# A change to a kernel

A Trainium2 kernel in raw Bass. Each change is traced through the code before it is run; then its result is given, and at the end why.

## The inputs

From the reference program:

~~~python
D_MODEL = 1024
BATCH = 1
SEQ = 256
DEPTH = 2
CHUNK = 64
PLE_DIM = 256
RMS_EPS = 1e-6
LRU_WIDTH = D_MODEL // 2
LRU_BLOCKS = 8
LRU_BLOCK = LRU_WIDTH // LRU_BLOCKS
CONV_WIDTH = 4
LRU_C = 8.0
ATT_HEADS = 8
ATT_HEAD_DIM = 64
ATT_WIDTH = ATT_HEADS * ATT_HEAD_DIM
IDX_HEADS = 8
IDX_DIM = 64
MAX_TOP_K = 256
Q_BLOCK = 128
N_BUCKETS = 32
MAX_DISTANCE = 128
EV_SPLIT = (LRU_WIDTH, LRU_WIDTH, ATT_WIDTH, ATT_WIDTH, ATT_WIDTH, IDX_HEADS * IDX_DIM, IDX_DIM, IDX_HEADS)
EV_IN = LRU_WIDTH * 2 + ATT_WIDTH * 3 + IDX_HEADS * IDX_DIM + IDX_DIM + IDX_HEADS
EV_OUT = LRU_WIDTH + ATT_WIDTH
RET_HEADS = 8
RET_QK_DIM = D_MODEL // RET_HEADS
RET_V_DIM = 2 * D_MODEL // RET_HEADS
RET_QK_WIDTH = RET_HEADS * RET_QK_DIM
RET_V_WIDTH = RET_HEADS * RET_V_DIM
OD_SPLIT = (RET_QK_WIDTH, RET_QK_WIDTH, RET_V_WIDTH, RET_V_WIDTH)
OD_IN = 2 * RET_QK_WIDTH + 2 * RET_V_WIDTH
ROPE_BASE = 10000.0
GN_EPS = 1e-5
N_GROUPS = 4
EXPERTS_PER_GROUP = 8
TOP_K_EXPERTS = 2
~~~

The reference program's inputs, by name, type and shape:

~~~text
x: float32 [1, 256, 1024]
p: float32 [2, 1, 256, 256]
rel_bias: float32 [32, 8]
mix_norm_g: float32 [2, 1024]
ffn_norm_g: float32 [2, 1024]
ple_norm_g: float32 [2, 1024]
ev_w_in: float32 [1, 1024, 3144]
ev_conv_w: float32 [1, 4, 512]
ev_conv_b: float32 [1, 512]
ev_lru_wa: float32 [1, 8, 64, 64]
ev_lru_ba: float32 [1, 512]
ev_lru_wx: float32 [1, 8, 64, 64]
ev_lru_bx: float32 [1, 512]
ev_lru_lambda: float32 [1, 512]
ev_q_norm_g: float32 [1, 64]
ev_k_norm_g: float32 [1, 64]
ev_w_out: float32 [1, 1024, 1024]
od_w_in: float32 [1, 1024, 6144]
od_gn_g: float32 [1, 2048]
od_w_out: float32 [1, 2048, 1024]
moe_w_group: float32 [2, 1024, 4]
moe_w_expert: float32 [2, 1024, 32]
moe_w_gate: float32 [2, 32, 1024, 512]
moe_w_up: float32 [2, 32, 1024, 512]
moe_w_down: float32 [2, 32, 512, 1024]
ple_w_up: float32 [2, 256, 1024]
ple_w_gate: float32 [2, 1024, 1024]
~~~

## The kernel

This version passes the check below. Parts that the changes do not touch are left out, as marked.

~~~python
from contextlib import ExitStack
import concourse.bass as bass
from concourse import mybir
ALU = mybir.AluOpType
ACT = mybir.ActivationFunctionType
F32 = mybir.dt.float32
I32 = mybir.dt.int32
BF16 = mybir.dt.bfloat16
AX = mybir.AxisListType.X
ds = bass.ds
P = 128
D = 1024
KD = D // P
S = 256
NT = S // P
BLK = 512
SLOT = KD * BLK
RING = 6
NSLOT = 10
DEPTH = 3
SPARE = RING
EARLY = 4
TAIL = NSLOT * SLOT + 2336
NH = 8
HD = 64
CH = 64
TOPK = 64
TOP = 2
NE = 32
LAST = NE - 1
NG = 4
EPG = NE // NG
FF = 512
KF = FF // P
PAIRS = 2 * S
TOK = 32
UNITS = S // TOK
QUARTERS = 4
QD = D // QUARTERS
VD = 256
EPS = 1e-6
GN_EPS = 1e-5
GELU_C = 0.7978845608028654
BANKS = 8
VECS = 82
KEPT = 4 * P + PAIRS + 2 * NE + EPG + NH + VECS
REL0 = S - 1
MASK = -1.0e30
TAKEN = -3.0e38
OUTSIDE = -1.0e38
class Loads:
    def __init__(self):
        even = [("iq", 0), ("q", 1), ("xa", 2), ("k", 3), ("ga", 4), ("v", 5), ("out0", 0), ("out1", 1)]
        odd = [("gate0_0", 7), ("gate0_1", 9), ("rq0", 0), ("rq1", 1), ("rk0", 2), ("rk1", 3), ("rv0", 4), ("rv1", 5),
               ("rv2", 0), ("rv3", 1), ("rg0", 2), ("rg1", 3), ("rg2", 4), ("rg3", 5)]
        odd += [(f"rout{c}", c) for c in range(4)]
        self.plain = [even, odd, [("gate1_0", 7), ("gate1_1", 2)]]
        self.at, self.turn, used = {}, {}, [0] * (NSLOT + 1)
        for name, slot in sum(self.plain, [("up0", NSLOT), ("up1", NSLOT)]):
            used[slot] += not name.startswith("gate")
            self.at[name], self.turn[name] = slot, used[slot]
GATE, UP, DOWN = range(3)
AHEAD = (GATE, DEPTH)
LENT = (UP, DEPTH)
EXPERT_SLOTS = [[[2, 3, 4], [5, 9, 8], [0, 7, 1]], [[4, 5, 9], [8, 0, 1], [7, 2, 3]]]
def ring_turn(kind, e):
    return e % DEPTH if kind != GATE or e < DEPTH else (e - 1) % DEPTH
def earlier(l, kind, j):
    apart = DEPTH if kind == GATE else LAST
    return l * sum(ring_turn(kind, e) == j for e in range(NE) if e != apart)
ROTATED = ("rq0", "rq1", "rk0", "rk1")
PRODUCTS = "a", "c", "b", "d", "a2", "b2", "c2"
HALF = KD // 2
SEVEN = ("rk0", "rk1", "rv0", "rv1", "rv2", "rv3")
LAST_BANKS = {"last_b": "yT3_0", "last_d": "yT3_1", "last_c": "gain1"}
GATE_LAG, BACK_LAG = 2, 4
HEAD_STEPS = NH + BACK_LAG
# ... lines 78 to 82 left out
    after = lambda l: [f"{w}{l}_{t}{i}" for t in range(2) for w in ("hT", "gate") for i in range(2)]
# ... lines 84 to 117 left out
    bank, turn, used = {}, {}, [0] * BANKS
# ... lines 119 to 131 left out
        bank[name], turn[name] = b, used[b]
    return bank, turn
def trunk(nc, x, ple_norm_g, ev_w_in, ev_w_out, od_w_in, od_w_out, moe_w_gate, moe_w_up, moe_w_down, ple_w_up,
          ple_w_gate, l_kept, l_bias, l_index, l_lru, l_route, l_p, c_rope, c_decay, out):
    loads = Loads()
    JOBS = pe_jobs()
    assert len(set(JOBS)) == len(JOBS)
    BANK, TURN = banks_of(JOBS)
    bias_scratch = nc.dram_tensor("bias_scratch", (NH, BLK), F32).ap()
    bias_copies = nc.dram_tensor("bias_copies", (P, NH * BLK), F32).ap()
    with ExitStack() as ctx:
        def sb(name, shape, dt=F32):
            return ctx.enter_context(nc.sbuf_tensor(name, shape, dt))
        def sem(name):
            return ctx.enter_context(nc.semaphore(name))
# ... lines 147 to 155 left out
        ident, before, ones, headmean = (cmain[:, i * P:(i + 1) * P] for i in range(4))
# ... lines 157 to 181 left out
        ps = ctx.enter_context(nc.psum_tensor("ps", [P, BANKS, 512], F32))
        def view(off, *dims, base=arena):
            n = 1
            for d in dims:
                n *= d
            assert base is not arena or off + n <= 18720, off + n
            v = base[:, off:off + n]
            names = "abcd"[:len(dims)]
            if len(dims) == 1:
                return v
            return v.rearrange(f"p ({' '.join(names)}) -> p {' '.join(names)}", **dict(zip(names, dims)))
        xT2 = xT[:, :, :].rearrange("p k s -> p (k s)")
        lent = h[:, :, :].rearrange("p t d -> p (t d)").rearrange("p (k n) -> p k n", k=KD // 2)
        def held(i, k, cols):
            return big[:, i * SLOT:i * SLOT + k * cols].rearrange("p (k n) -> p k n", k=k)
        def slot(name, k, cols):
            return held(loads.at[name], k, cols)
        R = 0
# ... lines 200 to 237 left out
        def out_quarters():
            return [held(loads.at[f"rout{2 + i}"], HALF, D)[:, :, BLK * j:BLK * j + BLK] for i in range(2) for j in range(2)]
# ... lines 240 to 261 left out
        shareT = view(o, S); o += 256
        yb = view(o, QD); o += 256
        landed = [sem(f"landed{i}") for i in range(NSLOT + 1)]
        weights_landed = [[sem(f"{w}_landed{j}") for w in ("gate", "up", "down")] for j in range(DEPTH)]
# ... lines 266 to 295 left out
        usq_ready, uroot_ready = sem("usq_ready"), sem("uroot_ready")
        ya_ready = sem("ya_ready")
        max_ready, exp_ready, probs_ready = sem("max_ready"), sem("exp_ready"), sem("probs_ready")
        h_ready = sem("h_ready")
        rlog_ready, rexp_ready = sem("rlog_ready"), sem("rexp_ready")
        assign_ready = sem("assign_ready")
        info_ready, rk_ready, wgt_ready = sem("info_ready"), sem("rk_ready"), sem("wgt_ready")
        dgain_ready = sem("dgain_ready")
        apart_ready, pick_begun, pick_ready = sem("apart_ready"), sem("pick_begun"), sem("pick_ready")
        first_pick = sem("first_pick")
        weigh_begun, share_ready = sem("weigh_begun"), sem("share_ready")
        picked_full, gu_full, share_full, y_full = (sem("picked_full"), sem("gu_full"), sem("share_full"), sem("y_full"))
        tanh_done, share_taken, y_taken = sem("tanh_done"), sem("share_taken"), sem("y_taken")
        xturn_done, xe_ready, gated_done, hid_done, hidT_ready = (sem("xturn_done"), sem("xe_ready"), sem("gated_done"),
                                                                  sem("hid_done"), sem("hidT_ready"))
        combined = sem("combined")
        ple_scaled = sem("ple_scaled")
        sig_ready, sig_used = sem("sig_ready"), sem("sig_used")
        rot_parts, rot_ready = sem("rot_parts"), sem("rot_ready")
        inner_ready = sem("inner_ready")
        out_sums_ready, out_tiles_ready, out_parts_used = sem("out_sums_ready"), sem("out_tiles_ready"), sem("out_parts_used")
        sums_ready, tiles_ready, values_ready = sem("sums_ready"), sem("tiles_ready"), sem("values_ready")
        gn_ready, gn_root = sem("gn_ready"), sem("gn_root")
        gtanh_ready, gtanh_used, ret_y_ready = sem("gtanh_ready"), sem("gtanh_used"), sem("ret_y_ready")
        ro_ready = sem("ro_ready")
        def bank(name):
            return ps[:, BANK[name], :]
        def full(eng, name):
            eng.wait_ge(bank_full[BANK[name]], TURN[name])
        def emptied(name, ins):
            ins.then_inc(bank_free[BANK[name]], 1)
        def taken(eng, name):
            eng.wait_ge(bank_free[BANK[name]], TURN[name])
        def units(l, e):
            return UNITS * (NE * l + 1) + e * UNITS
        def pick_units(l, e):
            return UNITS * (NE + 1) * l + e * UNITS
        def done(l, e):
            return UNITS * NE * l + e * UNITS
        class Steps:
            def __init__(self, eng, sem):
                self.eng, self.sem, self.n = eng, sem, 0
            def __call__(self, ins):
                self.n += 1
                ins.then_inc(self.sem, 1)
            def sync(self):
                self.eng.wait_ge(self.sem, self.n)
        def bc(ap, axis, shape):
            return ap.unsqueeze(axis).to_broadcast(shape)
        even = ev_w_in[0].rearrange("(k p) n -> p k n", p=P)
        oddw = od_w_in[0].rearrange("(k p) n -> p k n", p=P)
        COL = {"xa": 0, "ga": 512, "q": 1024, "k": 1536, "v": 2048, "iq": 2560}
# ... lines 348 to 350 left out
        RELEASE = {"iq": "iq1", "q": "q1", "xa": "xa1", "k": "k1", "ga": "ga1", "v": "v1", "out1": "out_11",
# ... lines 352 to 356 left out
        def product_of(m, t):
            return rkraw[:, t, :] if m < 2 else rv[:, t, (m - 2) * 512:(m - 1) * 512]
        def quarters(m):
            w = held(loads.at[SEVEN[m]], KD, BLK)
            return [w[:, HALF * i:HALF * i + HALF, VD * j:VD * j + VD] for i in range(2) for j in range(2)]
        BLOCK_READ = {"out0": 1, "rout0": 2, "rout1": 3}
        block = ctx.enter_context(nc.Block())
        @block.sync
        def _(sync):
# ... lines 366 to 383 left out
            def read_by(name):
                if name in BLOCK_READ:
                    sync.wait_ge(block_read, BLOCK_READ[name])
                else:
                    full(sync, RELEASE[name])
            def expert_read(l, kind, e):
                sync.wait_ge(y_full if kind == DOWN else gu_full, units(l, e) + UNITS)
            def slot_free(i):
                if i in holder:
                    how, *what = holder[i]
                    how(*what)
            def plain(name):
                i = loads.at[name]
                slot_free(i)
                dst, src = source(name)
                if name.startswith("gate"):
                    for n in range(2):
                        sync.dma_start(dst[:, 2 * n:2 * n + 2, :], src[:, 2 * n:2 * n + 2, :]).then_inc(
                            gate_piece_landed[2 * int(name[6]) + n], 16)
                else:
                    sync.dma_start(dst, src).then_inc(landed[i], 16)
                holder[i] = read_by, name
            def expert(l, kind, e, j):
                w = (eg, eu, ed)[kind][l]
                dst = held(EXPERT_SLOTS[l][j][kind], *((KF, D) if kind == DOWN else (KD, BLK)))
                sync.dma_start(dst.unsqueeze(1), w[:, ds(e, 1), :, :]).then_inc(weights_landed[j][kind], 16)
            def last_halves(l, kind):
                k = (KF if kind == DOWN else KD) // 2
                dst = held(EXPERT_SLOTS[l][LAST % DEPTH][kind], *((KF, D) if kind == DOWN else (KD, BLK)))
                for i in range(2):
                    sync.dma_start(dst[:, i * k:(i + 1) * k, :], (eg, eu, ed)[kind][l][:, LAST, i * k:(i + 1) * k, :]).then_inc(
                        half_landed[kind - 1][i], 16)
            def arena_free(l):
                if l:
                    full(sync, "yT3_1")
                else:
                    taken(sync, "logit1_3")
# ... lines 421 to 437 left out
            for l in range(2):
# ... lines 439 to 459 left out
                sync.dma_start(held(SPARE, KD, BLK), eg[l][:, AHEAD[1], :, :]).then_inc(spare_landed, 16)
                sync.wait_ge(h_seeded, QUARTERS * (l + 1))
                sync.dma_start(lent, eu[l][:, LENT[1], 0:KD // 2, :]).then_inc(lent_landed, 16)
                full(sync, f"up{l}_11")
# ... lines 464 to 495 left out
        def _(pe):
            next_job = [0]
            def begin(name):
                j = next_job[0]
                assert JOBS[j] == name, (JOBS[j], name)
                next_job[0] += 1
                if TURN[name] > 1:
                    pe.wait_ge(bank_free[BANK[name]], TURN[name] - 1)
                return bank(name)
            def end(name, ins):
                ins.then_inc(bank_full[BANK[name]], 1)
            def arrived(name):
                pe.wait_ge(landed[loads.at[name]], 16 * loads.turn[name])
                return name
            def transposes(name, sources, base=0):
                b = begin(name)
                for i, src in enumerate(sources):
                    ins = nc.tensor.transpose(b[:, i * P:(i + 1) * P], src, ident)
                end(name, ins)
            def features(names, w, rhs):
                for half, name in enumerate(names):
                    b = begin(name)
                    for i in range(2):
                        m = 2 * half + i
                        for k in range(KD):
                            ins = nc.tensor.matmul(b[:, i * S:(i + 1) * S], w[:, k, m * P:(m + 1) * P], rhs[:, k, :],
                                                   start=k == 0, stop=k == KD - 1)
                    end(name, ins)
            def tokens(names, w, first=0):
                for t, name in enumerate(names, first):
                    b = begin(name)
                    for k in range(KD):
                        ins = nc.tensor.matmul(b, xT[:, k, t * P:(t + 1) * P], w[:, k, :], start=k == 0,
                                               stop=k == KD - 1)
                    end(name, ins)
            def rows(name, lhs, blocks, kper, tiles=range(NT)):
                part = held_rows(name, tiles, kper)
                for i, blk in enumerate(blocks):
                    part(lhs, blk, i * kper, kper * len(blocks))
            def held_rows(name, tiles=range(NT), kper=4, ended=True):
                banks = {}
                def part(lhs, blk, k0, kt):
                    pieces = blk.startswith("gate")
                    w = slot(blk if pieces else arrived(blk), kper, D)
                    for t in tiles:
                        jobs = [f"{name}_{t}{half}" for half in range(2)]
                        turns = [(half, kk) for half in range(2) for kk in range(kper)]
                        if pieces and k0 == 0:
                            turns = [(half, kk) for kk in range(kper) for half in range(2)]
                        for half, kk in turns:
                            job, k = jobs[half], k0 + kk
                            if k == 0:
                                banks[job] = begin(job)
                            if pieces and half == 0 and kk % 2 == 0:
                                pe.wait_ge(gate_piece_landed[k // 2], 16 * (int(blk[4]) + 1))
                            ins = nc.tensor.matmul(banks[job], lhs(k, t), w[:, kk, half * 512:(half + 1) * 512],
                                                   start=k == 0, stop=k == kt - 1)
                            if k == kt - 1 and ended:
                                end(job, ins)
                    if blk in BLOCK_READ:
                        ins.then_inc(block_read, 1)
                return part
            def gain_rows(l):
                b = begin(f"gain{l}")
                pe.wait_ge(dgain_ready, l + 1)
                for q in range(QUARTERS):
                    ins = nc.tensor.matmul(b[TOK * q:TOK * q + TOK, 0:QD], ones[:, 0:TOK], dgain[:, 2 * q:2 * q + 2, :],
                                           start=True, stop=True)
                end(f"gain{l}", ins)
# ... lines 565 to 600 left out
            def head_means(names, srcs):
                for i, (name, src) in enumerate(zip(names, srcs)):
                    b = begin(name)
                    taken(pe, src)
                    end(name, nc.tensor.matmul(b, headmean, sq[:, i, :], start=True, stop=True))
# ... lines 606 to 656 left out
            def moe(l):
                def embed(t, half, k):
                    name = f"up{l}_{t}{half}"
                    w = slot(f"up{l}", 2, D)
                    ins = nc.tensor.matmul(bank(name) if k else begin(name), pT[:, l, k, t * P:(t + 1) * P],
                                           w[:, k, half * 512:(half + 1) * 512], start=k == 0, stop=k == 1)
                    if k:
                        end(name, ins)
                def turn_rows(t):
                    pe.wait_ge(xn_ready, NT * (2 * l + 1) + t + 1)
                    for c in range(2):
                        transposes(f"ffnT{l}_{t}{c}", [xn_t[:, t, k * P:(k + 1) * P] for k in range(4 * c, 4 * c + 4)])
                def route(t):
                    for c in range(2):
                        taken(pe, f"ffnT{l}_{t}{c}")
                    b = begin(f"route{l}_{t}")
                    for k in range(KD):
                        ins = nc.tensor.matmul(b[:, 0:NG + NE], xT[:, k, t * P:(t + 1) * P], wroute[:, l, k, :],
                                               start=k == 0, stop=k == KD - 1)
                    end(f"route{l}_{t}", ins)
                def settled(b):
                    pe.wait_ge(bank_free[b], max(TURN[j] for j in JOBS[:next_job[0]] if BANK[j] == b))
# ... lines 679 to 696 left out
                A = assign[:, 2].rearrange("p t g e -> p t (g e)")
# ... lines 698 to 702 left out
                end(f"count{l}", nc.tensor.matmul(b[:, 96:96 + NE], before, A[:, 1, :], start=False, stop=True))
                def gather(ready, by):
                    if ready is not None:
                        pe.wait_ge(pick_ready, ready)
                    for t in range(NT):
                        for q in range(QUARTERS):
                            ins = nc.tensor.matmul(ps[TOK * q:TOK * q + TOK, 4, 0:QD], pick[:, t, :],
                                                   xn_t[:, t, q * QD:(q + 1) * QD], start=t == 0, stop=t == NT - 1)
                    ins.then_inc(picked_full, by)
                def weights(kind, n, j, e=None):
                    if (kind, e) == AHEAD:
                        pe.wait_ge(spare_landed, 16 * (l + 1))
                        return held(SPARE, KD, BLK)
                    if kind == GATE and e is None:
                        j = (j - 1) % DEPTH
                    elif e is not None:
                        n = n if kind != GATE or e < DEPTH else (e - 1) // DEPTH
                        j = ring_turn(kind, e)
                    if kind == GATE or e != LAST:
                        pe.wait_ge(weights_landed[j][kind], 16 * earlier(l, kind, j) + 16 + n * 16)
                    return held(EXPERT_SLOTS[l][j][kind], *((KF, D) if kind == DOWN else (KD, BLK)))
                def gate_up(nn, j, by, e=None):
                    w = [weights(kind, n, j, e).rearrange("p k (b h n) -> p k h b n", b=2, h=2)
                         for kind, n in ((GATE, nn[0]), (UP, nn[1]))]
# ... lines 727 to 730 left out
                    for k in range(KD):
                        if e == LAST and k % (KD // 2) == 0:
                            pe.wait_ge(half_landed[0][k // (KD // 2)], 16 * (l + 1))
                        for i in range(4):
                            ins = nc.tensor.matmul(ps[TOK * i:TOK * i + TOK, 5, 0:2 * P].rearrange("p (b n) -> p b n", b=2),
                                                   xe[:, k, :], (low if k < KD // 2 else w)[i // 2][:, k, i % 2],
                                                   start=k == 0, stop=k == KD - 1)
                    ins.then_inc(gu_full, by)
                def turn_share(by):
                    for t in range(NT):
                        for q in range(QUARTERS):
                            ins = nc.tensor.matmul(ps[TOK * q:TOK * q + TOK, 6, t * P:(t + 1) * P], share[:, t, :], ident,
                                                   start=True, stop=True)
                    ins.then_inc(share_full, by)
                def down(nn, j, by, peeled=None):
                    if peeled == 0:
                        taken(pe, f"up{l}_11")
                    wd = weights(DOWN, nn[1], j, peeled)
                    for k in range(KF):
                        if peeled == LAST and k % (KF // 2) == 0:
                            pe.wait_ge(half_landed[1][k // (KF // 2)], 16 * (l + 1))
                        for q in range(QUARTERS):
                            ins = nc.tensor.matmul(ps[TOK * q:TOK * q + TOK, 7, 0:QD], hidT[:, k, :],
                                                   wd[:, k, q * QD:(q + 1) * QD], start=k == 0, stop=k == KF - 1)
                    ins.then_inc(y_full, by)
                def combine(by):
                    for t in range(NT):
                        for q in range(QUARTERS):
                            ins = nc.tensor.matmul(ps[:, q, t * QD:(t + 1) * QD], shareT[TOK * q:TOK * q + TOK, t * P:(t + 1) * P],
                                                   yb[TOK * q:TOK * q + TOK, :], start=False, stop=True,
                                                   skip_group_check=True)
                    ins.then_inc(combined, by)
                def step(e, n, j, peeled=None):
                    u, p = units(l, e), pick_units(l, e)
                    pe.wait_ge(xe_ready, u + UNITS)
                    gate_up(n, j, UNITS, peeled)
                    gather(p + 2 * UNITS, UNITS)
                    pe.wait_ge(share_ready, done(l, e) + UNITS)
                    turn_share(UNITS)
                    pe.wait_ge(hidT_ready, u + UNITS)
                    down(n, j, UNITS, peeled)
                    pe.wait_ge(share_taken, u + UNITS)
                    pe.wait_ge(y_taken, u + UNITS)
                    if peeled == 0:
                        pe.wait_ge(h_seeded, QUARTERS * (l + 1))
                    combine(UNITS)
                def chunks(e, n, j, peeled=None):
                    with pe.Fori(1, UNITS + 1) as c:
                        u = units(l, e)
                        gather(pick_units(l, e) + c, 1)
                        pe.wait_ge(xe_ready, u + c)
                        gate_up(n, j, 1, peeled)
                        pe.wait_ge(share_ready, done(l, e) + c)
                        turn_share(1)
                        pe.wait_ge(hidT_ready, u + c)
                        down(n, j, 1, peeled)
                        pe.wait_ge(share_taken, u + c)
                        pe.wait_ge(y_taken, u + c)
                        combine(1)
                def experts(one):
                    for e in range(EARLY):
                        one(e, (e // DEPTH, e // DEPTH), e % DEPTH, e)
                    with pe.Fori(0, (LAST - EARLY) // DEPTH) as it:
                        for j in range(DEPTH):
                            one(it * DEPTH + EARLY + j, (it + (EARLY - 1 + j) // DEPTH, it + (EARLY + j) // DEPTH),
                                (EARLY + j) % DEPTH)
                    one(LAST, (LAST // DEPTH, LAST // DEPTH), LAST % DEPTH, LAST)
                def after():
                    def turn_sums(t):
                        pe.wait_ge(h_ready, NT * (3 * l + 1) + t + 1)
                        for c in range(2):
                            transposes(f"hT{l}_{t}{c}", [h[:, t, k * P:(k + 1) * P] for k in range(4 * c, 4 * c + 4)])
                    turn_sums(0)
                    for t in range(NT):
                        for c in range(2):
                            taken(pe, f"hT{l}_{t}{c}")
                        part = held_rows(f"gate{l}", (t,))
                        for i in range(2):
                            part(lambda k, t: xT[:, k, t * P:(t + 1) * P], f"gate{l}_{i}", 4 * i, 8)
                            if (t, i) == (0, 0):
                                turn_sums(1)
                            if (l, t, i) == (0, 1, 0):
                                first_rows(0)
                embed(1, 1, 0)
                settled(4)
                pe.wait_ge(first_pick, l + 1)
                gather(None, UNITS)
                embed(1, 1, 1)
                for b in (5, 6):
                    settled(b)
                for q in range(1, QUARTERS):
                    begin(f"acc{l}_{q}")
                    pe.sem_inc(bank_full[BANK[f"acc{l}_{q}"]], 1)
                pe.wait_ge(info_ready, l + 1)
                count = pe.value_load(most[0:1, l:l + 1], min_val=0, max_val=S)
                at = next_job[0]
                pe.br_cond(count < TOK + 1, on_true=f"narrow{l}", on_false=f"wide{l}")
                with nc.body(f"narrow{l}", valid_engines=[pe.engine]):
                    experts(step)
                    onward = pe.mark_branch_hint_location()
                    after()
                    pe.br(f"combined{l}").branch_hint(onward)
                with nc.body(f"wide{l}", valid_engines=[pe.engine]):
                    next_job[0] = at
                    pe.wait_ge(h_seeded, QUARTERS * (l + 1))
                    experts(chunks)
                    after()
                    pe.br(f"combined{l}")
                nc.switch_bb(f"combined{l}")
            def first_rows(t):
                pe.wait_ge(xn_ready, NT * 2 + t + 1)
                for c in range(2):
                    transposes(f"mixT1_{t}{c}", [xn_t[:, t, k * P:(k + 1) * P] for k in range(4 * c, 4 * c + 4)])
            moe(0)
            for t in range(NT):
                for c in range(2):
                    taken(pe, f"mixT1_{t}{c}")
                for w in ROTATED[:2]:
                    tokens([f"{w}_{t}"], slot(arrived(w), KD, BLK), t)
                if t == 0:
                    first_rows(1)
            def turn_rotated(i):
                for t in range(NT):
                    n = 2 * i + t
                    pe.wait_ge(rot_ready, n + 1)
                    transposes(f"{ROTATED[i]}T_{t}", [rotd[:, n % 2, j * P:(j + 1) * P] for j in range(4)])
            def products(m):
# ... lines 858 to 862 left out
                for i in PRODUCTS:
# ... lines 864 to 868 left out
                    for k in range(HALF):
                        ins = nc.tensor.matmul(b, lhs[:, k, :], rhs[:, k, :], start=k == 0 and len(i) == 1, stop=k == HALF - 1,
                                               skip_group_check=True)
                    end(name, ins)
# ... lines 873 to 886 left out
            def out_block(c):
                for t in range(NT):
                    taken(pe, f"yT{c}_{t}")
                routs(lambda k, t: yT[k // 4][:, k % 4, t * P:(t + 1) * P], f"rout{c}", 4 * c, 8)
# ... lines 891 to 922 left out
            def out_product(job, lhs, rhs, fresh=True):
                b = begin(job) if fresh else bank(job)
                for k in range(HALF):
                    ins = nc.tensor.matmul(b, lhs[:, k, :], rhs[:, k, :], start=k == 0 and fresh, stop=k == HALF - 1,
                                           skip_group_check=True)
                end(job, ins)
# ... lines 929 to 943 left out
        def _(act):
            a = Steps(act, act_step)
            sc = nc.scalar
            def load(dst, src, s):
                act.dma_start(dst, src).then_inc(s, 16)
            load(kept[:, :], l_kept, const_loaded)
            load(view(R + 3072, NH + BLK)[0:NE, :], l_bias, table_loaded)
            def norm(i, ready, tiles=range(NT)):
                for t in tiles:
                    act.wait_ge(*ready(t))
                    sc.activation(xn[:, t * D:(t + 1) * D], h[:, t, :], ACT.Square,
                                  accum_out=nrm[:, t:t + 1]).then_inc(sumsq_ready, 1)
            def copy_out(name, dst, src, scale=1.0):
                full(act, name)
                emptied(name, sc.activation(dst, src, ACT.Copy, scale=scale))
            def scaled_half(name, g, t):
                full(act, name)
                for i in range(4):
                    ins = sc.activation(xT[:, 4 + i, t * P:(t + 1) * P], bank(name)[:, i * P:(i + 1) * P], ACT.Identity,
                                        scale=g[:, 4 + i:5 + i])
                emptied(name, ins)
# ... lines 965 to 970 left out
            act.wait_ge(lamabs_ready, 1)
            sc.activation(sp[:, 1, :], sp[:, 0, :], ACT.Exp, scale=-1.0).then_inc(lamexp_ready, 1)
            for i in range(2):
                copy_out(f"iq{i}", iqT[:, 2 * i:2 * i + 2, :].rearrange("p m s -> p (m s)"), bank(f"iq{i}"))
# ... lines 975 to 981 left out
            def raw_and_square(name, which, i):
                full(act, name)
                a(sc.activation(qkT[:, which, 2 * i:2 * i + 2, :].rearrange("p m s -> p (m s)"), bank(name), ACT.Copy))
                emptied(name, sc.activation(sq[:, i, :], bank(name), ACT.Square))
# ... lines 986 to 997 left out
            def roots(first):
                for i in range(2):
                    act.wait_ge(qms_ready, first + i + 1)
                    sc.activation(rsq[:, i, :], rsq[:, i, :], ACT.Sqrt).then_inc(qstd_ready, 1)
            roots(0)
            act.wait_ge(pads_zero, 1)
# ... lines 1004 to 1021 left out
            act.wait_ge(gelu_in, 1)
            sc.activation(gsq, gsq, ACT.Tanh, scale=GELU_C).then_inc(gelu_tanh, 1)
            act.wait_ge(bias_stored, 16)
            act.wait_ge(z_ready, 1)
            a(sc.activation(aa, thr, ACT.Exp, scale=-1.0))
            sc.activation(tz, thr, ACT.Tanh).then_inc(az_ready, 1)
            act.wait_ge(usq_ready, 1)
            sc.activation(tz, tz, ACT.Sqrt).then_inc(uroot_ready, 1)
            for t in range(NT):
                copy_out(f"v{t}", v_t[:, t, :], bank(f"v{t}"))
# ... lines 1032 to 1045 left out
            def mixed(t):
                scaled_half(f"mixT1_{t}1", gmix[:, 1, :], t)
            def moe(l):
                norm(2 * l + 1, lambda t: (h_ready, NT * 3 * l + t + 1))
                for t in range(NT):
                    name = f"ffnT{l}_{t}1"
                    full(act, name)
                    for i in range(4):
                        ins = sc.activation(xT[:, 4 + i, t * P:(t + 1) * P], bank(name)[:, i * P:(i + 1) * P],
                                            ACT.Identity, scale=gffn[:, l, 4 + i:5 + i])
                    emptied(name, ins)
                def embedded(t, half):
                    name = f"up{l}_{t}{half}"
                    full(act, name)
                    a(sc.activation(raw[:, t, half * 512:(half + 1) * 512], bank(name), ACT.Copy))
                    emptied(name, sc.activation(bank(name), bank(name), ACT.Square,
                                                accum_out=nrm[:, 4 + 2 * t + half:5 + 2 * t + half]))
                def seed(q):
                    sc.activation(ps[:, q, :].rearrange("p (t n) -> p t n", t=NT), h[:, :, q * QD:(q + 1) * QD],
                                  ACT.Copy).then_inc(h_seeded, 1)
                full(act, f"route{l}_1")
                for q, half in ((1, "00"), (3, "01"), (2, "10")):
# ... lines 1068 to 1072 left out
                act.wait_ge(rlog_ready, l + 1)
                sc.activation(ex, ex, ACT.Exp).then_inc(rexp_ready, 1)
                embedded(1, 1)
                act.wait_ge(info_ready, l + 1)
                def tanh(value, by):
                    act.wait_ge(gu_full, value)
                    sc.activation(th[0:2 * TOK].rearrange("p b n -> p (b n)"), ps[0:2 * TOK, 5, 0:2 * P], ACT.Tanh,
                                  scale=0.5).then_inc(tanh_done, by)
                def take_share(value, by):
                    act.wait_ge(share_full, value)
                    sc.activation(shareT, ps[:, 6, 0:S], ACT.Copy).then_inc(share_taken, by)
                def take_y(value, by):
                    act.wait_ge(y_full, value)
                    sc.activation(yb, ps[:, 7, 0:QD], ACT.Copy).then_inc(y_taken, by)
                count = act.value_load(most[0:1, l:l + 1], min_val=0, max_val=S)
                with act.If(count < TOK + 1):
                    with act.Fori(0, NE) as e:
                        for take in (tanh, take_share, take_y):
                            take(units(l, e) + UNITS, UNITS)
                with act.Else():
                    with act.Fori(0, NE) as e:
                        with act.Fori(1, UNITS + 1) as c:
                            for take in (tanh, take_share, take_y):
                                take(units(l, e) + c, 1)
                for n in range(4):
                    if n < NT:
                        t = n
                        copy_out(f"hT{l}_{t}1", xT[:, 4:8, t * P:(t + 1) * P], bank(f"hT{l}_{t}1").rearrange(
                            "p (m s) -> p m s", m=4))
                    name = f"gate{l}_{n // 2}{n % 2}"
                    if n >= 2:
                        act.wait_ge(sig_used, 4 * l + n - 1)
                    full(act, name)
                    emptied(name, sc.activation(sig[:, n % 2, :], bank(name), ACT.Tanh, scale=0.5))
                    if n == 1 and l == 0:
                        norm(2, lambda t: (h_ready, NT * 2 + t + 1), (0,))
                        mixed(0)
            moe(0)
            norm(2, lambda t: (h_ready, NT * 2 + t + 1), (1,))
            mixed(1)
            def turned_out(j):
                i, c = divmod(j, 2)
                for t in range(NT):
                    name = f"{ROTATED[j]}T_{t}"
                    copy_out(name, rkT[:, i, 4 * c:4 * c + 4, t * P:(t + 1) * P],
                             bank(name).rearrange("p (h s) -> p h s", h=4))
# ... lines 1119 to 1130 left out
            for n in range(8):
# ... lines 1132 to 1134 left out
                full(act, name)
                sc.activation(rota[:, n % 2, 0, :], bank(name), ACT.Tanh, scale=0.5).then_inc(gtanh_ready, 1)
            for i, dst in (("a", OP1), ("b", OP5), ("c", OP7)):
                copy_out(f"last_{i}", dst, bank(f"last_{i}"))
            moe(1)
        @block.vector
        def _(dve):
            v = Steps(dve, dve_step)
            ve = nc.vector
            def normalise(i, t):
                dve.wait_ge(sumsq_ready, NT * i + t + 1)
                ve.tensor_scalar(nrm[:, 2 + t:3 + t], nrm[:, t:t + 1], 1.0 / D, EPS, ALU.mult,
                                 ALU.add).then_inc(ms_ready, 1)
                dve.wait_ge(rstd_ready, NT * i + t + 1)
                ve.tensor_scalar(xn[:, t * D:(t + 1) * D], h[:, t, :], nrm[:, 2 + t:3 + t], None,
                                 ALU.mult).then_inc(xn_ready, 1)
            def scaled_half(name, g, t):
                full(dve, name)
                emptied(name, ve.tensor_tensor(xT[:, 0:4, t * P:(t + 1) * P], bank(name).rearrange("p (m s) -> p m s", m=4),
                                               bc(g[:, 0:4], 2, [P, 4, P]), ALU.mult))
            def add_rows(name, norm=None):
                for t in range(NT):
                    for half in range(2):
                        job = f"{name}_{t}{half}"
                        hh = h[:, t, half * 512:(half + 1) * 512]
                        full(dve, job)
                        emptied(job, ve.tensor_tensor(hh, hh, bank(job), ALU.add))
                        taken(dve, job)
                    dve.sem_inc(h_ready, 1)
                    if t == 0 and norm is not None:
                        normalise(norm, 0)
# ... lines 1166 to 1294 left out
            for t in range(NT):
# ... lines 1296 to 1309 left out
                v.sync()
                ve.tensor_scalar(soft[:, 0, t, :], soft[:, 0, t, :], -1.0, None, ALU.mult).then_inc(max_ready, 1)
            for t in range(NT):
                keys = (t + 1) * P
# ... lines 1314 to 1318 left out
            def gain_diagonals(l):
                ve.tensor_tensor(dgain, bc(ident, 1, [P, KD, P]), bc(gffn[:, l, :], 2, [P, KD, P]),
                                 ALU.mult).then_inc(dgain_ready, 1)
                full(dve, f"gain{l}")
                emptied(f"gain{l}", ve.transpose(gT, bank(f"gain{l}")[:, 0:QD].rearrange("p (m k) -> p k m", k=KD)))
            gain_diagonals(0)
            add_rows("out", 1)
            def mixed(t):
                scaled_half(f"mixT1_{t}0", gmix[:, 1, :], t)
            def moe(l):
                def turned(t):
                    name = f"ffnT{l}_{t}0"
                    full(dve, name)
                    emptied(name, ve.tensor_tensor(xT[:, 0:4, t * P:(t + 1) * P],
                                                   bank(name).rearrange("p (m s) -> p m s", m=4),
                                                   bc(gffn[:, l, 0:4], 2, [P, 4, P]), ALU.mult))
# ... lines 1335 to 1369 left out
                v.sync()
                ve.tensor_scalar(chosen, rest, TAKEN, None, ALU.is_equal).then_inc(assign_ready, 1)
                v(ve.tensor_tensor(ex[:, :, 0:NG], grp, bc(best, 2, [P, NT, NG]), ALU.subtract))
                v(ve.tensor_tensor(ex[:, :, NG:NG + 1], top[:, :, 1:2], top[:, :, 0:1], ALU.subtract))
# ... lines 1374 to 1388 left out
                def weighed():
# ... lines 1390 to 1402 left out
                    ins.then_inc(wgt_ready, 1)
                def turn_picked(value, pick_value, turn, by):
                    dve.wait_ge(picked_full, pick_value)
                    ve.transpose(xe, ps[:, 4, 0:QD].rearrange("p (m k) -> p k m", k=KD)).then_inc(xturn_done, by)
                    dve.wait_ge(xturn_done, turn)
                    ve.tensor_tensor(xe, xe, gT, ALU.mult).then_inc(xe_ready, by)
                def hidden(value, by):
                    t2, u2 = th[0:2 * TOK].rearrange("p b n -> p (b n)"), ps[0:2 * TOK, 5, 0:2 * P]
                    dve.wait_ge(tanh_done, value)
                    ve.scalar_tensor_tensor(out=t2, in0=t2, scalar=1.0, in1=u2, op0=ALU.add,
                                            op1=ALU.mult).then_inc(gated_done, by)
                    dve.wait_ge(gated_done, value)
                    for b in range(2):
                        ins = ve.scalar_tensor_tensor(
                            out=hid[2 * TOK * b:2 * TOK * b + 2 * TOK].rearrange("p m k -> p (m k)"), in0=th[0:2 * TOK, b, :],
                            scalar=0.5, in1=ps[2 * TOK:P, 5, b * P:(b + 1) * P], op0=ALU.mult, op1=ALU.mult)
                    ins.then_inc(hid_done, by)
                    dve.wait_ge(hid_done, value)
                    ve.transpose(hidT, hid.rearrange("p m k -> p k m")).then_inc(hidT_ready, by)
                def turn_narrow(e):
                    turn_picked(units(l, e) + UNITS, pick_units(l, e) + UNITS, done(l, e) + UNITS, UNITS)
                def hidden_narrow(e):
                    hidden(units(l, e) + UNITS, UNITS)
# ... lines 1426 to 1453 left out
                        turn_narrow(e + 1)
                    hidden_narrow(NE - 1)
                with dve.Else():
                    v.n = at
                    weighed()
                    with dve.Fori(0, EARLY) as e:
                        with dve.Fori(1, UNITS + 1) as c:
                            turn_picked(units(l, e) + c, pick_units(l, e) + UNITS + c, done(l, e) + c, 1)
                            hidden(units(l, e) + c, 1)
                    scaled()
                    with dve.Fori(EARLY, NE) as e:
                        with dve.Fori(1, UNITS + 1) as c:
                            turn_picked(units(l, e) + c, pick_units(l, e) + UNITS + c, done(l, e) + c, 1)
                            hidden(units(l, e) + c, 1)
                for t in range(NT):
                    hq = h[:, t, :].rearrange("p (q n) -> p q n", q=QUARTERS)
                    dve.wait_ge(combined, UNITS * NE * (l + 1))
                    ve.tensor_copy(hq, ps[:, 0:QUARTERS, t * QD:(t + 1) * QD]).then_inc(h_ready, 1)
                    if t == 1:
                        dve.wait_ge(h_ready, NT * (3 * l + 2))
                        for q in range(QUARTERS):
                            dve.sem_inc(bank_free[BANK[f"acc{l}_{q}"]], 1)
                    full(dve, f"hT{l}_{t}0")
                    emptied(f"hT{l}_{t}0", ve.tensor_copy(xT[:, 0:4, t * P:(t + 1) * P],
                                                          bank(f"hT{l}_{t}0").rearrange("p (m s) -> p m s", m=4)))
                for n in range(4):
                    t, half = divmod(n, 2)
                    cols = slice(half * 512, (half + 1) * 512)
                    taken(dve, f"gate{l}_{t}{half}")
                    ve.scalar_tensor_tensor(out=sigp[:, n % 2, :], in0=sig[:, n % 2, :], scalar=1.0,
                                            in1=ple[:, t, cols], op0=ALU.add, op1=ALU.mult).then_inc(sig_used, 1)
                    dve.wait_ge(sig_used, 4 * l + n + 1)
                    ins = ve.scalar_tensor_tensor(out=h[:, t, cols], in0=sigp[:, n % 2, :], scalar=0.5, in1=h[:, t, cols],
                                                  op0=ALU.mult, op1=ALU.add)
                    if l == 1:
# ... lines 1489 to 1491 left out
                    if half == 1:
                        v.sync()
                        dve.sem_inc(h_ready, 1)
                        normalise(2, t)
                        mixed(t)
            moe(0)
            def token_sums():
                ve.tensor_tensor(S1, A21, A22, ALU.add).then_inc(sums_ready, 1)
                ve.tensor_tensor(S3, A11, A21, ALU.subtract).then_inc(sums_ready, 1)
                dve.wait_ge(sums_ready, 2)
                ve.tensor_tensor(S2, S1, A11, ALU.subtract).then_inc(sums_ready, 1)
                dve.wait_ge(sums_ready, 3)
                ve.tensor_tensor(S4, A12, S2, ALU.subtract).then_inc(sums_ready, 1)
            def third_tile(m):
                dve.wait_ge(landed[loads.at[SEVEN[m]]], 16 * loads.turn[SEVEN[m]])
                B11, B12, B21, B22 = quarters(m)
                ve.tensor_tensor(T3, B22, B12, ALU.subtract).then_inc(tiles_ready, 1)
            def first_tile(m):
                B11, B12, B21, B22 = quarters(m)
                ve.tensor_tensor(B12, B12, B11, ALU.subtract).then_inc(tiles_ready, 1)
            def second_tile(m):
                B11, T1, B21, B22 = quarters(m)
                dve.wait_ge(tiles_ready, 4 * m + 2)
                ve.tensor_tensor(T2, B22, T1, ALU.subtract).then_inc(tiles_ready, 1)
            def fourth_tile(m):
                B11, T1, B21, B22 = quarters(m)
                dve.wait_ge(tiles_ready, 4 * m + 3)
                ve.tensor_tensor(T4, B21, T2, ALU.subtract).then_inc(tiles_ready, 1)
            dve.wait_ge(odd_loaded, 32)
            def rotate(n, source, done):
                t = n % 2
                if n >= 2:
                    dve.wait_ge(rot_ready, n - 1)
                src = source.rearrange("p (h a d) -> p h a d", h=4, a=2)
                pb = rota[:, n % 2, 1, :].rearrange("p (h a d) -> p h a d", h=4, a=2)
                cs, sn = (rope[:, t, j, :] for j in range(2))
                v(ve.tensor_tensor(rota[:, n % 2, 0, :].rearrange("p (h d) -> p h d", h=4),
                                   source.rearrange("p (h d) -> p h d", h=4), bc(cs, 1, [P, 4, P]), ALU.mult))
                v(ve.tensor_tensor(pb[:, :, 0, :], src[:, :, 1, :], bc(sn[:, 0:64], 1, [P, 4, 64]), ALU.mult))
                done(ve.tensor_tensor(pb[:, :, 1, :], src[:, :, 0, :], bc(sn[:, 64:128], 1, [P, 4, 64]), ALU.mult))
# ... lines 1532 to 1574 left out
            def odd_back(c, t):
                name = f"yT{c}_{t}"
                full(dve, name)
                emptied(name, ve.tensor_tensor(yT[c][:, :, t * P:(t + 1) * P],
                                               bank(name).rearrange("p (k s) -> p k s", k=4),
                                               bc(ggn[:, 4 * c:4 * c + 4], 2, [P, 4, P]), ALU.mult))
# ... lines 1581 to 1677 left out
        def _(pool):
# ... lines 1679 to 1683 left out
            def root(i):
                for t in range(NT):
                    pool.wait_ge(ms_ready, NT * i + t + 1)
                    po.tensor_tensor(nrm[:, 2 + t:3 + t], nrm[:, 2 + t:3 + t], neghalf[:, 0:1],
                                     ALU.pow).then_inc(rstd_ready, 1)
# ... lines 1689 to 1695 left out
            def moe(l):
                root(2 * l + 1)
                def pick_rows(e, columns, turn, by):
                    po.tensor_tensor(apart, bc(columns, 1, [P, NT, TOK]),
                                     rk[:, 0, :, ds(e, 1)].to_broadcast([P, NT, TOK]),
                                     ALU.subtract).then_inc(apart_ready, by)
                    pool.wait_ge(apart_ready, turn)
                    pool.sem_inc(pick_begun, 1)
                    po.tensor_scalar(pick, apart, 0.0, None, ALU.is_equal).then_inc(pick_ready, by)
                def weigh(e, turn, by):
                    pool.wait_ge(pick_ready, turn)
                    pool.sem_inc(weigh_begun, 1)
                    po.tensor_tensor(share, pick, rk[:, 1, :, ds(e, 1)].to_broadcast([P, NT, TOK]), ALU.mult).then_inc(share_ready, by)
                def rstd():
                    pool.wait_ge(ple_ms_ready, l + 1)
                    po.tensor_tensor(nrm[:, 2:4], nrm[:, 2:4], neghalf[:, 0:2], ALU.pow).then_inc(ple_rstd_ready, 1)
# ... lines 1712 to 1718 left out
                    def picked_and_weighed(e):
                        pool.wait_ge(picked_full, pick_units(l, e))
                        pick_rows(e, iota[:, 1:1 + TOK], done(l, e) + UNITS, UNITS)
                        pool.wait_ge(share_full, units(l, e))
                        weigh(e, pick_units(l, e) + UNITS, UNITS)
# ... lines 1724 to 1730 left out
                    def picked_and_weighed(e, c):
                        pool.wait_ge(picked_full, pick_units(l, e) + UNITS + c - 1)
                        pick_rows(e, iota[:, ds(c * TOK - (TOK - 1), TOK)], done(l, e) + c, 1)
                        pool.wait_ge(share_full, units(l, e) + c - 1)
                        weigh(e, pick_units(l, e) + c, 1)
# ... lines 1736 to 1745 left out
            root(2)
            pool.wait_ge(h_ready, NT * 3)
            pool.dma_start(decay, c_decay).then_inc(odd_loaded, 16)
            pool.dma_start(rope, c_rope).then_inc(odd_loaded, 16)
# ... lines 1750 to 1760 left out
_INS = ["x", "ple_norm_g", "ev_w_in", "ev_w_out", "od_w_in", "od_w_out", "moe_w_gate", "moe_w_up", "moe_w_down",
# ... lines 1762 to 1817 left out
def kernel(**inputs):
    import concourse.bacc as _bacc
    from concourse.bass_utils import run_bass_kernel_spmd as _run
    nc = _bacc.Bacc("TRN2", target_bir_lowering=False, num_devices=1)
    arrays, args = {}, []
    for name, a in _laid_out(inputs).items():
        arrays[f"in_{name}_dram"] = a
        args.append(nc.dram_tensor(f"in_{name}_dram", a.shape, mybir.dt.from_np(a.dtype), kind="ExternalInput").ap())
    args.append(nc.dram_tensor("out_dram", (1, S, D), F32, kind="ExternalOutput").ap())
    trunk(nc, *args)
    r = _run(nc, [arrays], core_ids=[0])
    return r.results[0]["out_dram"]
~~~

## The check

Each version is built for the chip and then run in the instruction-level simulator with its race detector on. The run must end, and the outputs must be finite and agree with the reference within bounds. A version can fail by a data race, a semaphore race, a deadlock, NaN or inf, wrong values, a read of memory that it has not written, or a refusal by the build. The simulator fills memory that was never written with NaN and refuses most reads of bytes that still belong to an earlier tile. The race detector takes semaphore waits and drains, with what follows from them, as order. Queue order serves between TensorE's matmuls and transposes, except in the row-tile case below; on another engine it does not order a compute instruction's write after an earlier compute instruction's read, whatever the distance. It also counts as data races, when nothing orders them, two engines on one PSUM bank and 32-partition quadrant, reads included; two matmuls from different row tiles of one tiling mode into one bank and quadrant; and two Pool instructions in which different Q7 cores both read or both write the same 16 partitions, the cores being counted from each operand's start partition. A wait on an engine's compute instruction covers its earlier compute instructions. Most reads of SBUF or PSUM bytes last written under another tensor's name are refused, padding included.

## Change 1, to the kernel above

~~~diff
--- before.py
+++ after.py
@@ -308,7 +308,8 @@
         tanh_done, share_taken, y_taken = sem("tanh_done"), sem("share_taken"), sem("y_taken")
         xturn_done, xe_ready, gated_done, hid_done, hidT_ready = (sem("xturn_done"), sem("xe_ready"), sem("gated_done"),
                                                                   sem("hid_done"), sem("hidT_ready"))
-        combined = sem("combined")
+        combined, tile_summed = sem("combined"), sem("tile_summed")
+        sum_left, sum_right = sem("sum_left"), sem("sum_right")
         ple_scaled = sem("ple_scaled")
         sig_ready, sig_used = sem("sig_ready"), sem("sig_used")
         rot_parts, rot_ready = sem("rot_parts"), sem("rot_ready")
@@ -753,8 +754,10 @@
                             ins = nc.tensor.matmul(ps[TOK * q:TOK * q + TOK, 7, 0:QD], hidT[:, k, :],
                                                    wd[:, k, q * QD:(q + 1) * QD], start=k == 0, stop=k == KF - 1)
                     ins.then_inc(y_full, by)
-                def combine(by):
+                def combine(by, peeled=None):
                     for t in range(NT):
+                        if t and peeled == LAST:
+                            ins.then_inc(tile_summed, 1)
                         for q in range(QUARTERS):
                             ins = nc.tensor.matmul(ps[:, q, t * QD:(t + 1) * QD], shareT[TOK * q:TOK * q + TOK, t * P:(t + 1) * P],
                                                    yb[TOK * q:TOK * q + TOK, :], start=False, stop=True,
@@ -773,7 +776,7 @@
                     pe.wait_ge(y_taken, u + UNITS)
                     if peeled == 0:
                         pe.wait_ge(h_seeded, QUARTERS * (l + 1))
-                    combine(UNITS)
+                    combine(UNITS, peeled)
                 def chunks(e, n, j, peeled=None):
                     with pe.Fori(1, UNITS + 1) as c:
                         u = units(l, e)
@@ -797,15 +800,14 @@
                     one(LAST, (LAST // DEPTH, LAST // DEPTH), LAST % DEPTH, LAST)
                 def after():
                     def turn_sums(t):
-                        pe.wait_ge(h_ready, NT * (3 * l + 1) + t + 1)
                         for c in range(2):
+                            pe.wait_ge((sum_left, sum_right)[c], NT * l + t + 1)
                             transposes(f"hT{l}_{t}{c}", [h[:, t, k * P:(k + 1) * P] for k in range(4 * c, 4 * c + 4)])
                     turn_sums(0)
                     for t in range(NT):
-                        for c in range(2):
-                            taken(pe, f"hT{l}_{t}{c}")
                         part = held_rows(f"gate{l}", (t,))
                         for i in range(2):
+                            taken(pe, f"hT{l}_{t}{i}")
                             part(lambda k, t: xT[:, k, t * P:(t + 1) * P], f"gate{l}_{i}", 4 * i, 8)
                             if (t, i) == (0, 0):
                                 turn_sums(1)
@@ -834,6 +836,8 @@
                     next_job[0] = at
                     pe.wait_ge(h_seeded, QUARTERS * (l + 1))
                     experts(chunks)
+                    pe.wait_ge(combined, UNITS * NE * (l + 1))
+                    pe.sem_inc(tile_summed, 1)
                     after()
                     pe.br(f"combined{l}")
                 nc.switch_bb(f"combined{l}")
@@ -1094,6 +1098,13 @@
                         with act.Fori(1, UNITS + 1) as c:
                             for take in (tanh, take_share, take_y):
                                 take(units(l, e) + c, 1)
+                for t in range(NT):
+                    if t:
+                        act.wait_ge(combined, UNITS * NE * (l + 1))
+                    else:
+                        act.wait_ge(tile_summed, l + 1)
+                    sc.activation(h[:, t, BLK:D].rearrange("p (q n) -> p q n", q=2), ps[:, 2:4, t * QD:(t + 1) * QD],
+                                  ACT.Copy).then_inc(sum_right, 1)
                 for n in range(4):
                     if n < NT:
                         t = n
@@ -1466,11 +1477,16 @@
                             turn_picked(units(l, e) + c, pick_units(l, e) + UNITS + c, done(l, e) + c, 1)
                             hidden(units(l, e) + c, 1)
                 for t in range(NT):
-                    hq = h[:, t, :].rearrange("p (q n) -> p q n", q=QUARTERS)
-                    dve.wait_ge(combined, UNITS * NE * (l + 1))
-                    ve.tensor_copy(hq, ps[:, 0:QUARTERS, t * QD:(t + 1) * QD]).then_inc(h_ready, 1)
+                    if t:
+                        dve.wait_ge(combined, UNITS * NE * (l + 1))
+                    else:
+                        dve.wait_ge(tile_summed, l + 1)
+                    ve.tensor_copy(h[:, t, 0:BLK].rearrange("p (q n) -> p q n", q=2),
+                                   ps[:, 0:2, t * QD:(t + 1) * QD]).then_inc(sum_left, 1)
+                    for summed in (sum_left, sum_right):
+                        dve.wait_ge(summed, NT * l + t + 1)
+                    dve.sem_inc(h_ready, 1)
                     if t == 1:
-                        dve.wait_ge(h_ready, NT * (3 * l + 2))
                         for q in range(QUARTERS):
                             dve.sem_inc(bank_free[BANK[f"acc{l}_{q}"]], 1)
                     full(dve, f"hT{l}_{t}0")
~~~

### Trace

1. The diff, hunk by hunk.
- Semaphores: adds `tile_summed`, `sum_left`, `sum_right`.
- PE `combine`: new argument `peeled`; when `t and peeled == LAST`, `ins.then_inc(tile_summed, 1)` goes on the last matmul of tile 0. Touches PSUM banks 0 to 3.
- PE `step`: passes `peeled` to `combine`.
- PE `after`: `turn_sums` waits on `sum_left`/`sum_right` per half in place of `h_ready`; `taken(pe, hT...)` moves inside the `i` loop.
- PE wide branch: waits on `combined`, then `pe.sem_inc(tile_summed, 1)`.
- ACT `moe`: new copies of `ps[:, 2:4, t*QD:(t+1)*QD]` into `h[:, t, BLK:D]`, incrementing `sum_right`; tile 0 gated by `tile_summed`, tile 1 by `combined`.
- DVE `moe`: the copy shrinks to banks 0:2 and `h[:, t, 0:BLK]`, incrementing `sum_left`; same gates; waits on both sums, then `dve.sem_inc(h_ready, 1)`; the `h_ready` wait before freeing `acc` banks is removed.

2. Which branch runs? `pe.br_cond(count < TOK + 1, ...)` takes `narrow` when the value in `most[0:1, l]` is at most 32. The lines that write `most` are left out. The constants give `PAIRS = 2 * S` = 512 assignments over `NE` = 32 experts, a mean of 16 per expert against `TOK` = 32. The branch depends on data, once for each of two layers; both branches are traced below, and `narrow` in at least one layer is the likely case.

3. Narrow branch, the last `combine`, run by hand. `one(LAST, ..., LAST)` calls `step` with `peeled` = 31, hence `combine(8, 31)`. `QD` = 256.
- t = 0: q = 0..3 write `ps[:, q, 0:256]`, all 128 partitions of banks 0, 1, 2, 3.
- t = 1: the condition holds, and `ins` is the matmul of t = 0, q = 3, which takes `tile_summed` += 1, value l + 1.
- t = 1: q = 0..3 write `ps[:, q, 256:512]`, again all 128 partitions of banks 0 to 3. The last takes `combined` += 8.
`ins` is bound at t = 1, and that matmul carried no increment before, so the builder sees one increment per instruction. Total `combined` after layer 0: 32 × 8 = 256 = `UNITS * NE * 1`, unchanged.

4. Does the increment on q = 3 cover q = 0..2 of tile 0? The operands `shareT[TOK*q:TOK*q+TOK, ...]` put each q on its own row tile and its own bank. The Trainium skill, "TensorE: Matmul & The Clock Gate", states that matmuls finish in program order even across tiles, so one increment on the last is sound. The check also says a wait on an engine's compute instruction covers its earlier compute instructions. Tile 0's data is complete when `tile_summed` reaches l + 1.

5. What runs once `tile_summed` is met? DVE: `dve.wait_ge(tile_summed, l + 1)`, then `ve.tensor_copy(h[:, 0, 0:BLK]..., ps[:, 0:2, 0:256])` reads banks 0 and 1, all four quadrants. ACT: `act.wait_ge(tile_summed, l + 1)`, then `sc.activation(..., ps[:, 2:4, 0:256], ACT.Copy)` reads banks 2 and 3. The question: are these reads ordered against the tile-1 matmuls that write columns 256:512 of the same banks?
- Reads after the writes? The wait covers PE instructions up to t = 0, q = 3 only. The tile-1 matmuls come later in the PE queue and signal through `combined`, which the t = 0 readers do not wait on. Earlier DVE waits (`tanh_done`, `gated_done`, `hid_done` in `hidden_narrow(NE - 1)`) and the ACT wait on `y_full` in `take_y` concern instructions before the last `combine`.
- Writes after the reads? `combine` has no wait between t = 0 and t = 1; the first PE wait on `sum_left` or `sum_right` is in `turn_sums(0)`, after both tiles have been issued.
Neither direction is ordered. The columns are disjoint, but the Trainium skill, "PSUM — Partial Sum Buffer", says two engines on one bank and quadrant collide even at different addresses, and that guards go by bank and quadrant. The check counts that pairing as a data race. DVE reading bank 0 columns 0:256 against PE writing bank 0 columns 256:512 is such a pair, as are banks 1, 2 and 3. The old line `dve.wait_ge(combined, UNITS * NE * (l + 1))` ordered this for both tiles; for t = 0 it is gone.

6. Wide branch. `chunks` calls `combine(1)` with `peeled` left at None, so no increment comes from a matmul. PE then runs `pe.wait_ge(combined, 256 * (l + 1))`, which is met on completion of the last matmul, and only then `pe.sem_inc(tile_summed, 1)`. Readers of tile 0 start after every matmul into banks 0 to 3. This path is ordered, and either branch adds exactly 1 per layer, matching `l + 1`.

7. ACT against DVE on PSUM. DVE reads banks 0:2, ACT banks 2:4; no bank is shared. Their SBUF writes are `h[:, t, 0:512]` and `h[:, t, 512:1024]`, disjoint. Shapes are [128, 2, 256] on both sides; ScalarE may read PSUM in fp32 and write SBUF.

8. Counts. `sum_left` and `sum_right` each gain 2 per layer. DVE waits for `NT * l + t + 1`: 1, 2 in layer 0, then 3, 4. PE waits for the same values in `turn_sums(0)` and `turn_sums(1)`. Each semaphore has one incrementing engine in order. `h_ready` still gains one per tile here, so `norm(2, ...)` at `NT * 2 + t + 1` and `pool.wait_ge(h_ready, NT * 3)` keep their totals. The removed wait is replaced: at t = 1 DVE has waited for both sums at `NT * l + 2` before it frees the `acc` banks.

9. Deadlock? ACT issues both new copies before `copy_out(hT{l}_01)`; they need only `tile_summed` and `combined`, both produced before `after()`. DVE t = 0: copy, wait for `sum_right` 1, `full(dve, hT_00)`, which PE supplies after `sum_left` 1. DVE t = 1 follows; PE's `turn_sums(1)` comes after `taken(pe, hT_00)` and the first `part`. No cycle forms among the printed lines.

10. The moved `taken`. `part(..., gate_i, 4 * i, 8)` reads `xT[:, k, tile t]` for k = 4i..4i+3. `hT{l}_{t}0` is emptied by DVE's copy into `xT[:, 0:4]`, `hT{l}_{t}1` by ACT's into `xT[:, 4:8]`; `taken(pe, hT{l}_{t}{i})` precedes the matching `part`. Transposes for c = 0 read `h` columns 0:512 behind `sum_left`, c = 1 columns 512:1024 behind `sum_right`, which matches the writers.

11. ACT's new write into `h`. `lent` aliases `h` and is read by PE as expert 3's up weights (part of `gate_up` is left out). Those matmuls precede the increment of `tile_summed` on PE, so the wait covers them. ACT's own `seed` reads of `h` signal `h_seeded`, on which PE waited before its first `combine`; the chain reaches the new write through `tile_summed`.

12. Weighing. One fault stands: in the narrow branch the tile-0 reads of banks 0 to 3 by DVE and ACT have no order against PE's tile-1 matmuls into the same banks and quadrants. It does not depend on timing, since the detector goes by waits, and it would be met at the end of the first layer that takes `narrow`. Counts, the wide path and the moved waits hold. A pass needs both layers to take `wide`, which a mean load of 16 makes unlikely. The forecast is a data race, a PSUM bank conflict.

Verdict before the run: it fails with a data race (chance of passing: 6 in 100).

### Result

The version failed with a data race.

~~~text
PsumBankConflict: PSUM bank conflict (core 0): DVE READ(ps) and the earlier PE WRITE(ps) both use PSUM bank 0, partitions 0-31, and nothing orders them: the earlier instruction is PE instruction #2678 and engine DVE is only synchronized with PE instructions through #2677.
Prior Instruction I-1565 :  PE Matmult out=[dt.float32@ps_set+256:[[4096, 128], [1, 256]]] in=[dt.float32@big_set+42240:[[43296, 32], [1, 256]], dt.float32@big_set+42112:[[43296, 32], [1, 128]]] start_tensor_calc=False stop_tensor_calc=True tile_size=(32, 128) tile_position=(0, 0) 
Current Instruction I-5981 : DVE TensorCopy wait:S[tile_summed]>=1 out=[dt.float32@h_set:[[2048, 128], [1, 512]]] in=[dt.float32@ps_set:[[4096, 128], [512, 2], [1, 256]]]  update:S[sum_left]++1
~~~

## Trying a fix

Step 5 found this fault. PE instruction #2678 is the first tile-1 matmul of the last `combine`, writing bank 0 from column 256. The DVE copy waits only for `tile_summed` >= 1, which reaches #2677. Tile 1 must wait for both tile-0 copies.

~~~diff
--- before.py
+++ after.py
@@ -759,4 +759,6 @@
                         if t and peeled == LAST:
                             ins.then_inc(tile_summed, 1)
+                            pe.wait_ge(sum_left, NT * l + 1)
+                            pe.wait_ge(sum_right, NT * l + 1)
                         for q in range(QUARTERS):
                             ins = nc.tensor.matmul(ps[:, q, t * QD:(t + 1) * QD], shareT[TOK * q:TOK * q + TOK, t * P:(t + 1) * P],
~~~

The DVE read of banks 0 and 1 and the ACT read of banks 2 and 3 now complete before any tile-1 matmul of the narrow branch, and layer 1 repeats this at count 3. Both copies need only `tile_summed`, already signalled, so no cycle arises; the tile-1 copies still wait for `combined`. The wide branch is untouched. The remaining risk is a later fault in the split copies or the moved `taken` waits, which the first stop hid. Chance of passing: 85 in 100.

The patched version passed the check.

The pass confirms the added order; the patched version was not run on a chip. It cures the fault and keeps the early tile-0 copies, but gives up the overlap of the matmuls into banks 0 and 1 with ACT's copy. "Tile 1 must wait for both tile-0 copies" is too strong: `sum_right` could be awaited before q = 2. "before any tile-1 matmul of the narrow branch" holds only for the last `combine`; experts 0 to 30 issued theirs earlier.

## Why change 1 failed

The deciding rule is in the check and in the Trainium skill, "PSUM — Partial Sum Buffer": two engines must not use one bank and 32-partition quadrant unordered, even on disjoint columns. Before the change, `dve.wait_ge(combined, UNITS * NE * (l + 1))` put every read after every write.

A chip can be harmed too, where the read and the write overlap in time. That page says such a collision raises an error status and mostly gives the reader wrong data (not run for this kernel).

The trace in hindsight. The forecast was right, and by the real cause. Step 5 decided it.

Step 2 rested on left-out lines and a mean of 512 / 32 = 16. The message settles it for layer 0, which took `narrow`; for layer 1 no message shows the branch. Step 11 rested partly on the left-out part of `gate_up`. The patched version keeps the split copies, `sum_left`, `sum_right` and the moved `taken`, and its pass agrees with steps 7, 8 and 10. The ACT pair on banks 2 and 3 was not reported; the wait on `sum_right` orders it.

To carry over. When a change releases a PSUM reader early with an increment in the middle of a matmul sequence, list the banks and quadrants that the later matmuls write. Disjoint columns of one bank do not make the overlap safe.
